# A change to a kernel

A Trainium2 kernel in Tile for eight cores. Each change is traced through the code before it is run; then its result is given, and at the end why.

## The inputs

From the reference program:

~~~python
D_MODEL = 1024
BATCH = 1
SEQ = 512
DEPTH = 1
N_HEADS = 8
HEAD_DIM = 64
N_KV = 2
GQA = N_HEADS // N_KV
CMP_BLOCK = 32
CMP_STRIDE = 16
SLC_BLOCK = 64
N_SLC = 16
WINDOW = 512
Q_BLOCK = 128
SLC_Q_BLOCK = 64
FORCE_SCORE = 1e4
SCALE = 1.0 / math.sqrt(HEAD_DIM)
CONV_WIDTH = D_MODEL
CONV_K = 3
D_FF = 4 * D_MODEL
EPS = 1e-6
NEG_INF = -1e30
QW = N_HEADS * HEAD_DIM
KVW = N_KV * HEAD_DIM
SPLITS = (QW, KVW, KVW, KVW, KVW, KVW, KVW, 3 * N_HEADS,
          CONV_WIDTH, CONV_WIDTH, CONV_WIDTH, D_MODEL, D_MODEL)
PROJ_WIDTH = sum(SPLITS)
SPLIT_POINTS = tuple(int(v) for v in np.cumsum(SPLITS)[:-1])
kernel_name = "hybrid_nsa_shortconv_gated_block"
_drawn_inputs = setup_float32
def setup_float32(seed: int = 0) -> dict:
    key = jax.random.key(0)
    ks = jax.random.split(key, 16)
    nrm = jax.random.normal
    L = DEPTH
    return {
        "x": nrm(ks[0], (BATCH, SEQ, D_MODEL), jnp.float32),
        "norm1_g": 1.0 + 0.1 * nrm(ks[1], (L, D_MODEL), jnp.float32),
        "w_in": nrm(ks[2], (L, D_MODEL, PROJ_WIDTH), jnp.float32) * D_MODEL ** -0.5,
        "q_norm_g": 1.0 + 0.1 * nrm(ks[3], (L, HEAD_DIM), jnp.float32),
        "k_norm_g": 1.0 + 0.1 * nrm(ks[4], (L, 3, HEAD_DIM), jnp.float32),
        "cmp_pos_k": 0.1 * nrm(ks[5], (L, CMP_BLOCK, HEAD_DIM), jnp.float32),
        "cmp_pos_v": 0.1 * nrm(ks[6], (L, CMP_BLOCK, HEAD_DIM), jnp.float32),
        "w_cmp_k": nrm(ks[7], (L, CMP_BLOCK * HEAD_DIM, HEAD_DIM), jnp.float32) * (CMP_BLOCK * HEAD_DIM) ** -0.5,
        "w_cmp_v": nrm(ks[8], (L, CMP_BLOCK * HEAD_DIM, HEAD_DIM), jnp.float32) * (CMP_BLOCK * HEAD_DIM) ** -0.5,
        "conv_w": nrm(ks[9], (L, CONV_K, CONV_WIDTH), jnp.float32) * CONV_K ** -0.5,
        "w_branch_a": nrm(ks[10], (L, QW, D_MODEL), jnp.float32) * QW ** -0.5,
        "w_branch_b": nrm(ks[11], (L, CONV_WIDTH, D_MODEL), jnp.float32) * CONV_WIDTH ** -0.5,
        "w_out": nrm(ks[12], (L, D_MODEL, D_MODEL), jnp.float32) * D_MODEL ** -0.5,
        "norm2_g": 1.0 + 0.1 * nrm(ks[13], (L, D_MODEL), jnp.float32),
        "w_up": nrm(ks[14], (L, D_MODEL, D_FF), jnp.float32) * D_MODEL ** -0.5,
        "w_down": nrm(ks[15], (L, D_FF, D_MODEL), jnp.float32) * D_FF ** -0.5,
    }
def setup_float32(seed=0):
    import zlib
    import numpy as np
    out = dict(_drawn_inputs(seed))
    spreads = {}
    factors = {'q_norm_g': 3.747, 'k_norm_g': 4.887, 'cmp_pos_k': 8.0}
    for name, (base, spread) in spreads.items():
        noise = np.random.default_rng([zlib.crc32(name.encode()), seed]).standard_normal(out[name].shape)
        drawn = base * np.exp(spread * noise) if base else spread * noise
        out[name] = __import__('jax').numpy.asarray(drawn.astype(out[name].dtype))
    for name, factor in factors.items():
        out[name] = (out[name] * factor).astype(out[name].dtype)
    return out
def setup_inputs():
    return {k: jnp.asarray(v).astype(jnp.bfloat16) for k, v in setup_float32(0).items()}
~~~

## The kernel

This version passes the check below. Parts that the changes do not touch are left out, as marked.

~~~python
import numpy as np
from concourse import bass, mybir
from concourse.kernels.custom_comms.operand import DstId, get_peer_info, remote_transfer
from concourse.masks import make_identity
from concourse.libnrt import PhysicalAddress, logical_to_physical_core_id
BF = mybir.dt.bfloat16
F = mybir.dt.float32
ALU = mybir.AluOpType
ACT = mybir.ActivationFunctionType
POOL = mybir.EngineType.Pool
EPS = 1e-6
NEG = -1e30
def input_shard_spec():
    quad = ("core_b", "hbm")
    return {
        "w_branch_a": (None, None, quad),
        "w_branch_b": (None, None, quad),
        "w_out": (None, None, quad),
        "w_up": (None, None, quad),
        "w_down": (None, quad, None),
    }
def rank_addr(arm, r):
    base = arm.logical - arm.logical % 8
    return PhysicalAddress.from_phys(logical_to_physical_core_id(base + r), node_id=arm.node_id_4)
def transfer(arm, r, src, dst, sem, mask=None):
    pa = rank_addr(arm, r)
    reach = get_peer_info(arm.pa, pa).peer_dma_mask
    return remote_transfer(
        dst_ids=[DstId(rid=pa.rid, pnc=pa.pnc)],
        dma_engine_mask=reach if mask is None else mask & reach,
        remote_sem=sem.sem,
        src=src,
        dst=dst,
    )
def a2a_masks(arm):
    masks = {}
    far = [r for r in range(8) if get_peer_info(arm.pa, rank_addr(arm, r)).peer_dma_mask != 0xFFFF]
    near = [r for r in range(8) if r not in far]
    reach = get_peer_info(arm.pa, rank_addr(arm, far[0])).peer_dma_mask
    fe = [e for e in range(16) if reach >> e & 1]
    ne = [e for e in range(16) if e not in fe]
    for n, r in enumerate(far):
        masks[r] = 1 << fe[2 * n] | 1 << fe[2 * n + 1]
    for n, r in enumerate(near):
        masks[r] = 1 << ne[2 * n] | 1 << ne[2 * n + 1]
    return masks
def consts():
    p = np.arange(128)[:, None]
    j = np.arange(512)[None, :] - 384
    d = np.where(j <= p, (j - p).astype(np.float64), NEG)
    t = 128 * np.arange(4)[None, :, None] + np.arange(128)[:, None, None]
    ce = 16 * np.arange(32)[None, None, :] + 31
    dc = np.where((t >= ce) & (ce < 512), -(t - ce).astype(np.float64), NEG).reshape(128, 128)
    slopes = np.broadcast_to(2.0 ** -(np.arange(8) + 1.0)[None, :], (128, 8))
    valid = (np.arange(128) >= 31).astype(np.float64)[:, None]
    return np.concatenate([d, dc, slopes, valid], axis=1).astype(np.float32)
def near_masks(arm, ranks):
    per = 16 // len(ranks)
    return {r: ((1 << per) - 1) << per * n for n, r in enumerate(ranks)}
def kernel(tc, ins, outs):
# ... lines 61 to 65 left out
    NCST = 512 + 128 + 8 + 1
# ... lines 67 to 72 left out
    ) as tf, tc.sbuf_pool(name="th", bufs=4) as th:
        with tc.manual_schedule():
            def T(shape, name, dt=BF, tag=None):
                return sb.tile(shape, dt, name=name, tag=tag or name)
            def TF(name):
                return tf.tile([128, 512], F, name=name, tag="f")
            def TH(name, shape=(128, 512)):
                return th.tile(list(shape), BF, name=name, tag="h")
            def bankS(name, shape=(128, 512), dt=F):
                return pss_.tile(list(shape), dt, name=name, tag="s")
            def bankT(name, shape=(128, 512), dt=F):
                return pst_.tile(list(shape), dt, name=name, tag="t")
            def fill(name, shape=(128, 512), dt=F):
                return psc_.tile(list(shape), dt, name=name, tag="c")
            def bankX(name, shape=(128, 512), dt=F):
                return psx_.tile(list(shape), dt, name=name, tag="x")
            def bankO(name, shape=(128, 512), dt=F):
                return pso_.tile(list(shape), dt, name=name, tag="o")
# ... lines 91 to 94 left out
            for _ in range(5):
                nc.tensor.matmul(warm[:], lhsT=ones[:, 0:128], rhs=ones[:], start=True, stop=True)
            def keep_warm(name, src, n):
                w = bankS(name)
                p = src.shape[0]
                for _ in range(n):
                    nc.tensor.matmul(w[:, 0 : src.shape[1]], lhsT=ones[0:p, 0:128], rhs=src, start=True, stop=True)
            def rows(ap):
                return ap.rearrange("(k p) n -> p k n", p=128)
            def kvcols(p, b):
                return rows(w_in[:, bass.ds((p // 4) * 64 + (512 + 128 * b), 64)])
# ... lines 106 to 123 left out
            pidv = nc.vector.partition_id()
            pidg = nc.gpsimd.partition_id()
            ident = T([128, 128], "ident")
            make_identity(nc, ident[:])
            onef = T([128, 1], "onef", F)
            nc.gpsimd.memset(onef[:], 1.0)
            epsT = T([128, 1], "epsT", F)
            nc.gpsimd.memset(epsT[:], EPS)
            blk = T([128, 128], "blk")
            nc.gpsimd.memset(blk[:], 0.0)
            for h in (0, 64):
                nc.gpsimd.memset(blk[h : h + 64, h : h + 64], 1.0 / 64)
            nc.gpsimd.dma_start(out=sr[0:3, 0:64], in_=ins["k_norm_g"][0])
            nc.gpsimd.dma_start(out=sr[3:4, 0:64], in_=ins["q_norm_g"][:, :])
            pos = T([32, 128], "pos")
            for s, pn in enumerate(("cmp_pos_k", "cmp_pos_v")):
                nc.gpsimd.dma_start(out=pos[:, 64 * s : 64 * s + 64], in_=ins[pn][0])
            nc.gpsimd.dma_start(out=hr[:], in_=ins["norm2_g"][0].rearrange("(k p) -> k p", p=128))
            nc.gpsimd.dma_start(out=cw[:], in_=ins["conv_w"][0][:, bass.ds((pidg % 4) * 256, 256)])
            wcmp = T([128, 32, 128], "wcmp")
            nc.gpsimd.memset(wcmp[0:64, :, 64:128], 0.0)
            nc.gpsimd.memset(wcmp[64:128, :, 0:64], 0.0)
            for s, b in ((0, 0), (1, 1)):
                nc.sync.dma_start(out=wk[:, :, s, :], in_=kvcols(pid, b))
            cst = T([128, NCST], "cst", F)
            nc.sync.dma_start(out=cst[:], in_=tab[:])
            for s, b in enumerate((3, 5)):
                nc.sync.dma_start(out=wv[:, :, 64 * s : 64 * s + 64], in_=kvcols(pid, b))
            nc.sync.dma_start(out=wvg[:], in_=rows(w_in[:, 1280:1304]))
            wcv = T([128, 8, 3, 256], "wcv")
            def load_wcv(b):
                nc.sync.dma_start(out=wcv[:, :, b, :], in_=rows(w_in[:, bass.ds((pid % 4) * 256 + (1304 + 1024 * b), 256)]))
            load_wcv(1)
            for s, (wn, pn) in enumerate((("w_cmp_k", "cmp_pos_k"), ("w_cmp_v", "cmp_pos_v"))):
                h = 64 * s
                nc.sync.dma_start(out=wcmp[h : h + 64, :, h : h + 64], in_=ins[wn][0].rearrange("(l d) o -> d l o", d=64))
            load_wcv(0)
            load_wcv(2)
            wg = T([128, 2, 8, 256], "wg")
            for b in (1, 0):
                nc.sync.dma_start(out=wg[:, b], in_=rows(w_in[:, bass.ds((pid % 4) * 256 + (4376 + 1024 * b), 256)]))
            wb = T([128, 8, 256], "wb")
            wa = T([128, 4, 256], "wa")
            wo = T([128, 8, 256], "wo")
            wu = T([128, 8, 1024], "wu")
            wd = T([128, 8, 4, 256], "wd")
            nc.sync.dma_start(out=wb[:], in_=rows(ins["w_branch_b"][0]))
            nc.sync.dma_start(out=wa[:], in_=rows(ins["w_branch_a"][0]))
            nc.sync.dma_start(out=wo[:], in_=rows(ins["w_out"][0]))
            def load_wu(k):
                nc.sync.dma_start(out=wu[:, k : k + 2, :], in_=rows(ins["w_up"][0][128 * k : 128 * k + 256, :]))
            load_wu(0)
            load_wu(2)
            u = T([128, 2, 258], "u")
            vc = T([32, 64], "vc")
            nc.gpsimd.memset(vc[:], 0.0)
            ZT = [T([128, 4, 256], f"ZT{c}") for c in range(2)]
            OT = T([128, 4, 256], "OT")
            MX = [T([128, 4, 2, 128], f"MX{c}") for c in range(2)]
            XP = [T([128, 4, 2, 128], f"XP{c}") for c in range(2)]
            DR = [[T([128, 256], f"DR{s}{h}") for h in range(2)] for s in range(4)]
            fin = [[T([128, 4, 256], f"fin{t}{g}") for g in range(2)] for t in range(2)]
            coll = tc.collective(
                replica_groups=[list(range(8))],
                shared_outs=[ZT[0][:], ZT[1][:], OT[:], MX[0][:], MX[1][:], XP[0][:], XP[1][:], fin[0][0][:], fin[0][1][:], fin[1][0][:], fin[1][1][:]]
                + [DR[s][h][:] for s in (1, 2, 3) for h in range(2)],
                sems=18,
            )
            cc = coll.__enter__()
            semZ0, semZ1, semO, semM0, semM1, semX0, semX1, semL, *semFD = cc.sems
            semZ = (semZ0, semZ1)
            semF, semD = [semFD[0:2], semFD[2:4]], semFD[4:]
            def send(transfers, src, block=False):
                engines = 0
                for t in transfers:
                    engines |= t.dma_engine_mask
                cc.remote_dma_fused(transfers, local_sem=semL)
                cc.wait_inc(semL, bin(engines).count("1"), acquire_for_writing=[src], block_collective=block)
            g1f = T([128, 8], "g1f", F)
            svf = T([128, 4], "svf", F)
            hf = T([128, 16], "hf", F)
            gT = bankX("gT", (128, 8), BF)
            nc.tensor.transpose(gT[:], gr[:], ident[0:8, 0:8])
            nc.vector.tensor_copy(g1f[:], gT[:])
            xg = T([128, 8, 514], "xg")
            nc.gpsimd.memset(xg[:, :, 0:2], 0.0)
            ssq = T([128, 4], "ssq", F)
            dump = tf.tile([128, 1024], BF, name="dump", tag="f")
            ps_k, ps_q = bankS("ps_k"), bankS("ps_q")
            ps_kc = None
            def turn_x(t):
                xt = bankT(f"xt{t}", (128, 8, 128), BF)
                for k in range(8):
                    nc.tensor.transpose(xt[:, k, :], xn[:, t, 128 * k : 128 * k + 128], ident[:])
                nc.vector.tensor_tensor(xg[:, :, 2 + 128 * t : 130 + 128 * t], xt[:], g1f[:].unsqueeze(2).to_broadcast([128, 8, 128]), ALU.mult)
                nc.scalar.activation(dump[:], xn[:, t, :], ACT.Square, accum_out=ssq[:, t : t + 1])
            def proj(ps, w, t):
                for k in range(8):
                    nc.tensor.matmul(ps[:, 128 * t : 128 * t + 128], lhsT=w(k), rhs=xg[:, k, 2 + 128 * t : 130 + 128 * t], start=k == 0, stop=k == 7)
# ... lines 223 to 268 left out
            def norm_sum(pn, s2):
                nc.tensor.matmul(pn[:], lhsT=blk[:], rhs=s2[:], start=True, stop=False)
                nc.tensor.matmul(pn[:], lhsT=ones[:, 0:128], rhs=De[:].rearrange("p t q -> p (t q)"), start=False, stop=True)
            def kc_part(ks):
                for k in ks:
                    nc.tensor.matmul(ps_kc[:], lhsT=wk[:, k, 0:2, :], rhs=xg[:, k, 2:514], start=k == 0, stop=k == 7)
# ... lines 275 to 319 left out
            def qk(i, b):
                n = 128 * (i + 1)
                h = 64 * b
                psss[i, b] = bankS(f"pss{i}{b}")
                nc.tensor.matmul(
                    psss[i, b][:, 0:n], lhsT=qn[h : h + 64, 128 * i : 128 * i + 128], rhs=kn[h : h + 64, 0:n], start=True, stop=True
                )
            def smax(i, b):
                n = 128 * (i + 1)
                sss[i, b] = TF(f"ss{i}{b}")
                nc.vector.tensor_tensor_reduce(
                    out=sss[i, b][:, 0:n], in0=psss[i, b][:, 0:n], in1=Bm[:, 512 - n : 512], scale=-1.0, scalar=3e38,
                    op0=ALU.add, op1=ALU.min, accum_out=nms[i][:, b : b + 1],
                )
            def pexp(i, b):
                n = 128 * (i + 1)
                nc.scalar.activation(
                    Ps[i][:, b, :], sss[i, b][:, 0:n], ACT.Exp, bias=nms[i][:, b : b + 1], scale=-1.0, accum_out=la[:, b, i : i + 1]
                )
            psv = {}
            v = T([128, 4, 132], "v")
            def vproj(i):
                if i % 2 == 0:
                    psv[i // 2] = bankO(f"psv{i // 2}", (128, 2, 132))
                for k in range(8):
                    nc.tensor.matmul(
                        psv[i // 2][:, i % 2, 0:131], lhsT=xg[:, k, 2 + 128 * i : 130 + 128 * i], rhs=wv[:, k, 0:131], start=k == 0, stop=k == 7
                    )
            def vout(i):
                nc.scalar.activation(v[:, i, 0:131], psv[i // 2][:, i % 2, 0:131], ACT.Copy, scale=rT[:, i : i + 1])
            oT = T([64, 512], "oT")
            oc = T([128, 4, 64], "oc", F)
            o_r = T([128, 4, 64], "o_r")
# ... lines 353 to 355 left out
            def turn(i):
                n = 128 * (i + 1)
                ptts[i] = bankT(f"ptt{i}", (128, 2 * n), BF)
                for j in range(2 * (i + 1)):
                    nc.tensor.transpose(
                        ptts[i][:, 128 * j : 128 * j + 128], Ps[i][:].rearrange("p b n -> p (b n)")[:, 128 * j : 128 * j + 128], ident[:]
                    )
                PTs[i] = T([128, 2 * n], f"PT{i}")
            def turn_v(i):
                n = 128 * (i + 1)
                nc.vector.tensor_copy(PTs[i][:], ptts[i][:])
            def pv(i):
                for b in range(2):
                    for kt in range(i + 1):
                        j = b * (i + 1) + kt
                        nc.tensor.matmul(
                            pso[:, i, 64 * b : 64 * b + 64], lhsT=PTs[i][:, 128 * j : 128 * j + 128], rhs=v[:, kt, 64 * b : 64 * b + 64],
                            start=kt == 0, stop=kt == i,
                        )
            def combine(*tiles):
                to = {}
                for i in tiles:
                    to[i] = T([128, 64], f"to{i}", F)
                    nc.vector.scalar_tensor_tensor(to[i][:], pso[:, i, 0:64], la[:, 0, i : i + 1], oc[:, i, :], ALU.mult, ALU.add)
                for i in tiles:
                    nc.vector.scalar_tensor_tensor(o_r[:, i, :], pso[:, i, 64:128], la[:, 1, i : i + 1], to[i][:], ALU.mult, ALU.add)
            def turn_o(i):
                otr = bankT(f"otr{i}", (64, 128), BF)
                nc.tensor.transpose(otr[:], o_r[:, i, :], ident[:])
                nc.scalar.copy(oT[:, 128 * i : 128 * i + 128], otr[:])
            c1 = T([128, 2, 258], "c1")
            c1r = T([128, 2, 258], "c1r")
            b0 = TH("b0", (128, 2, 256))
            bb = T([128, 2, 256], "bb")
            zT = T([128, 2, 256], "zT")
            pcv = {}
            def conv(b, ct, ks):
                n0 = 2 if b == 0 else 0
                if ks[0] == 0:
                    if b:
                        pcv[b, ct] = {(1, 0): fill, (1, 1): bankS, (2, 0): bankS, (2, 1): bankX}[b, ct](f"pscv{b}{ct}", (128, 258))
                    elif ct == 0:
                        both = bankS("pscv0", (128, 2, 256))
                        pcv[0] = both
                        pcv[0, 0], pcv[0, 1] = both[:, 0], both[:, 1]
                for k in ks:
                    nc.tensor.matmul(pcv[b, ct][:], lhsT=wcv[:, k, b, 128 * ct : 128 * ct + 128], rhs=xo[:, k, n0:258], start=k == 0, stop=k == 7)
            def conv_c(ct):
                nc.scalar.copy(c1[:, ct, :], pcv[1, ct][:])
                nc.gpsimd.tensor_tensor(c1r[:, ct, :], c1[:, ct, :], r2o[:], ALU.mult)
            def conv_u(ct):
                nc.vector.tensor_tensor(u[:, ct, :], pcv[2, ct][:], c1r[:, ct, :], ALU.mult)
            dg = T([128, 2, 3, 128], "dg")
            def taps(ct):
                for t in range(3):
                    nc.tensor.matmul(psy[:, ct, :], lhsT=dg[:, ct, t, :], rhs=u[:, ct, t : t + 256], start=t == 0, stop=t == 2)
            def z_out(ct):
                nc.vector.tensor_tensor(zT[:, ct, :], psy[:, ct, :], bb[:, ct, :], ALU.mult)
                gather(zT[:, ct, :], ZT[ct], semZ[ct])
            lo4, hi4, all8 = range(4), range(4, 8), range(8)
            pcs = T([128, 1], "pcs", F)
            kc1 = T([128, 32], "kc1")
            kc2 = T([64, 32], "kc2")
            kcl = T([64, 32], "kcl", F)
            kcr = T([64, 32], "kcr", F)
            kcn = T([64, 32], "kcn")
# ... lines 422 to 426 left out
            AX = mybir.AxisListType.X
            xo = T([128, 8, 258], "xo")
            row0g = (pidg // 4) * 256
            nc.gpsimd.tensor_copy(xo[:], xg[:, :, bass.ds(row0g, 258)])
            qk(3, 0)
            qk(3, 1)
            nc.gpsimd.tensor_copy(rBo[:], rB[:, bass.ds(row0g, 256)])
            nc.gpsimd.tensor_copy(r2o[:], r2[:, bass.ds(row0g, 258)])
            for ct in range(2):
                for t in range(3):
                    nc.gpsimd.tensor_scalar(dg[:, ct, t, :], ident[:], hf[:, 8 + 4 * ct + t : 9 + 4 * ct + t], None, ALU.mult)
            smax(3, 0)
            nc.vector.tensor_tensor(kcv[:, 0:512], ps_kc[:], rB[:], ALU.mult)
# ... lines 440 to 449 left out
            smax(2, 1)
            psc = bankX("psc", (128, 33))
            for l in range(32):
                nc.tensor.matmul(psc[:], lhsT=wcmp[:, l, :], rhs=kcv[:, l : l + 513 : 16], start=l == 0, stop=l == 31)
# ... lines 454 to 456 left out
            nc.vector.tensor_copy(pcs[:], psc[:, 32:33])
            nc.vector.tensor_scalar(kc1[:], psc[:, 0:32], pcs[:], None, ALU.add)
            nc.vector.tensor_tensor(kc2[:], kc1[0:64, :], kc1[0:64, :], ALU.mult)
            turn(3)
            smax(1, 0)
            pkc = bankX("pkc", (64, 32))
            nc.tensor.matmul(pkc[:], lhsT=blk[0:64, 0:64], rhs=kc2[:], start=True, stop=True)
            nc.scalar.activation(kcl[:], pkc[:], ACT.Ln, bias=epsT[0:64, :])
# ... lines 465 to 468 left out
            vproj(2)
            pvc = bankX("pvc", (32, 128), BF)
            nc.tensor.transpose(pvc[:], kc1[:], ident[:])
            nc.vector.scalar_tensor_tensor(kcn[:], kc1[0:64, :], svf[0:64, 2:3], kcr[:], ALU.mult, ALU.mult)
            nc.vector.tensor_copy(vc[0:31, :], pvc[0:31, 64:128])
            turn_v(3)
            pexp(1, 0)
            pexp(1, 1)
            conv(1, 0, lo4)
            qk(0, 1)
            pcc = bankX("pcc", (128, 4, 32))
            for i in range(4):
                nc.tensor.matmul(pcc[:, i, :], lhsT=qn[0:64, 128 * i : 128 * i + 128], rhs=kcn[:], start=True, stop=True)
            turn(2)
            smax(0, 0)
            smax(0, 1)
            vproj(3)
            nc.vector.tensor_tensor(sc[:], pcc[:], Bc[:], ALU.add)
            nc.vector.tensor_reduce(mc[:], sc[:], AX, ALU.max)
            turn_v(2)
            nc.vector.tensor_tensor(sc[:], sc[:], mc[:].unsqueeze(2).to_broadcast([128, 4, 32]), ALU.subtract)
            pexp(0, 0)
            pexp(0, 1)
            vout(2)
            vout(3)
            nc.scalar.activation(Pc[:], sc[:], ACT.Exp)
            nc.scalar.activation(ge[:].rearrange("p b i -> p i b"), v[:, :, 128:131], ACT.Exp, scale=-1.0)
            turn(1)
            turn_v(1)
            conv(1, 0, hi4)
            conv_c(0)
            turn(0)
            turn_v(0)
            ptc = bankX("ptc", (32, 512), BF)
            for i in range(4):
                nc.tensor.transpose(ptc[:, 128 * i : 128 * i + 128], Pc[:, i, :], ident[:])
            nc.vector.reciprocal(la[:], la[:])
            nc.vector.tensor_reduce(lc[:], Pc[:], AX, ALU.add)
            nc.vector.tensor_scalar(gs[:], ge[:], 1.0, None, ALU.add)
            nc.vector.reciprocal(lc[:], lc[:])
            nc.vector.tensor_copy(PTc[:], ptc[:])
            nc.vector.reciprocal(gs[:], gs[:])
            conv(1, 1, lo4)
            nc.vector.tensor_tensor(gs[:, 0, 0:1], gs[:, 0, 0:1], cst[:, 648:649], ALU.mult)
            nc.vector.scalar_tensor_tensor(la[:], la[:], 1e30, gs[:, 1:3, :], ALU.min, ALU.mult)
            nc.vector.scalar_tensor_tensor(lc[:], lc[:], 1e30, gs[:, 0, :], ALU.min, ALU.mult)
            pso = bankO("pso", (128, 4, 128))
            pv(3)
            pv(2)
            pco = bankX("pco", (128, 4, 64))
            for i in range(4):
                nc.tensor.matmul(pco[:, i, :], lhsT=PTc[:, 128 * i : 128 * i + 128], rhs=vc[:], start=True, stop=True)
            pv(1)
            pv(0)
            nc.vector.tensor_tensor(oc[:], pco[:], lc[:].unsqueeze(2).to_broadcast([128, 4, 64]), ALU.mult)
            conv(1, 1, hi4)
            conv_c(1)
            combine(3, 2)
            conv(0, 0, lo4)
            xtq = bankX("xtq", (128, 2, 2, 128), BF)
            for t in range(2):
                for ct in range(2):
                    nc.tensor.transpose(xtq[:, t, ct, :], xnq[:, t, 128 * ct : 128 * ct + 128], ident[:])
            turn_o(3)
            turn_o(2)
            combine(1, 0)
            nc.vector.tensor_copy(xTq[:], xtq[:])
            conv(0, 0, hi4)
            turn_o(1)
            turn_o(0)
            zero = T([128, 1], "zero", F)
            nc.gpsimd.tensor_scalar(zero[:], la[:, 0, 0:1], 0.0, None, ALU.mult)
            def gather(src, dst, sem):
                for arm in tc.SwitchCoreId([POOL], n=128):
                    me = arm.logical % 8
                    quad = [me - me % 4 + s for s in range(4)]
                    masks = near_masks(arm, quad)
                    send([transfer(arm, r, src, dst[:, me % 4], sem, masks[r]) for r in quad], src)
            for arm in tc.SwitchCoreId([POOL], n=128):
                me = arm.logical % 8
                masks = a2a_masks(arm)
                h = 64 * (me % 2)
                send(
                    [transfer(arm, r, oT[:, 256 * (r // 4) : 256 * (r // 4) + 256], OT[h : h + 64, me // 2, :], semO, masks[r]) for r in range(8)],
                    oT[:],
                )
            nc.gpsimd.tensor_copy(wu[0:1, 4:7:2, 0], oT[0:1, 0:2])
            load_wu(4)
            load_wu(6)
            sg, psg, gt = {}, {}, {}
            def gate(b, t, cts=(0, 1)):
                if cts[0] == 0:
                    psg[b, t] = bankS(f"psg{b}{t}", (128, 2, 128))
                for ct in cts:
                    for k in range(8):
                        nc.tensor.matmul(
                            psg[b, t][:, ct, :], lhsT=wg[:, b, k, 128 * ct : 128 * ct + 128], rhs=xo[:, k, 2 + 128 * t : 130 + 128 * t],
                            start=k == 0, stop=k == 7,
                        )
            def gate_out(b, t):
                gt[b, t] = TH(f"gt{b}{t}", (128, 2, 128))
                nc.vector.tensor_tensor(
                    gt[b, t][:], psg[b, t][:], rBo[:, 128 * t : 128 * t + 128].unsqueeze(1).to_broadcast([128, 2, 128]), ALU.mult
                )
                sg[b, t] = T([128, 2, 128], f"sg{b}{t}")
                nc.scalar.activation(sg[b, t][:], gt[b, t][:], ACT.Sigmoid, bias=zero[:])
            conv(0, 1, all8)
            nc.scalar.copy(b0[:], pcv[0][:])
            nc.gpsimd.tensor_tensor(bb[:], b0[:], rBo[:].unsqueeze(1).to_broadcast([128, 2, 256]), ALU.mult)
            conv(2, 0, all8)
            conv_u(0)
            conv(2, 1, all8)
            conv_u(1)
            psy = fill("psy", (128, 2, 256))
            taps(0)
            z_out(0)
            gate(1, 0, [0])
            taps(1)
            z_out(1)
            gate(1, 0, [1])
            gate_out(1, 0)
            nc.gpsimd.tensor_copy(wd[0:1, 0, 1:4, 0], zT[0:1, 1, 0:3])
            gate(0, 0)
            cc.wait_inc(semO, 16, acquire=[OT[:]])
            for ct in range(2):
                cc.wait_inc(semZ[ct], 16, acquire=[ZT[ct][:]])
            qs = pid % 4
            flip = {0: qs, 1: (pid + 1 + 2 * (pid % 2)) % 4, 2: (pid + 2) % 4, 3: (3 + 3 * qs) % 4}
            def load_wd(h, slots):
                for s in slots:
                    nc.sync.dma_start(
                        out=wd[:, h : h + 4, s, :], in_=rows(ins["w_down"][0][128 * h : 128 * h + 512, bass.ds(flip[s] * 256, 256)])
                    )
            load_wd(0, (3, 2, 1))
            ma = T([128, 2, 2, 128], "ma")
            mb = T([128, 2, 2, 128], "mb")
            mxs = T([128, 2, 2, 128], "mxs")
            psB, psA = {}, {}
            def branch_b(t):
                psB[t] = bankT(f"psB{t}", (128, 2, 128))
                for ct in range(2):
                    for k in (0, 2, 4, 6, 1, 3, 5, 7):
                        nc.tensor.matmul(
                            psB[t][:, ct, :], lhsT=wb[:, k, 128 * ct : 128 * ct + 128], rhs=ZT[k % 2][:, k // 2, 128 * t : 128 * t + 128],
                            start=k == 0, stop=k == 7,
                        )
            def branch_a(t):
                psA[t] = (bankO, fill)[t](f"psA{t}", (128, 2, 128))
                for ct in range(2):
                    for k in range(4):
                        nc.tensor.matmul(
                            psA[t][:, ct, :], lhsT=wa[:, k, 128 * ct : 128 * ct + 128], rhs=OT[:, k, 128 * t : 128 * t + 128],
                            start=k == 0, stop=k == 3,
                        )
            def mix_a(t):
                nc.vector.tensor_tensor(ma[:, t], psA[t][:], sg[0, t][:], ALU.mult)
            def mix_b(t):
                nc.vector.tensor_tensor(mb[:, t], psB[t][:], sg[1, t][:], ALU.mult)
                nc.vector.tensor_tensor(mxs[:, t], ma[:, t], mb[:, t], ALU.add)
                gather(mxs[:, t], MX[t], (semM0, semM1)[t])
            def scale_wu(ks):
                for k in ks:
                    nc.vector.tensor_scalar(wu[:, k, :], wu[:, k, :], hf[:, k : k + 1], None, ALU.mult)
            scale_wu((0, 1))
            gate_out(0, 0)
            branch_a(0)
            gate(1, 1)
            mix_a(0)
            gate_out(1, 1)
            scale_wu((2, 3))
            branch_b(0)
            mix_b(0)
            gate(0, 1)
            gate_out(0, 1)
            branch_a(1)
            branch_b(1)
            scale_wu((4,))
            mix_a(1)
            mix_b(1)
            keep_warm("warm2", ones[:], 2)
            scale_wu((5, 6))
            for t in range(2):
                cc.wait_inc((semM0, semM1)[t], 16, acquire=[MX[t][:]])
            xq = T([128, 2, 2, 128], "xq")
            xr = T([128, 2, 256], "xr", F)
            pxr = {}
            def pxr_turn(t):
                pxr[t] = fill(f"pxr{t}", (128, 256), BF)
                for ct in range(2):
                    nc.tensor.transpose(pxr[t][:, 128 * ct : 128 * ct + 128], xq[:, t, ct, :], ident[:])
                nc.vector.tensor_copy(xr[:, t, :], pxr[t][:])
            for t in range(2):
                psY = (bankX, bankO)[t](f"psY{t}", (128, 2, 128))
                for ct in range(2):
                    for m in range(4):
                        for ci in range(2):
                            nc.tensor.matmul(
                                psY[:, ct, :], lhsT=wo[:, 2 * m + ci, 128 * ct : 128 * ct + 128], rhs=MX[t][:, m, ci, :],
                                start=m == 0 and ci == 0, stop=m == 3 and ci == 1,
                            )
                nc.vector.tensor_tensor(xq[:, t], psY[:], xTq[:, t], ALU.add)
                if t == 0:
                    scale_wu((7,))
                    keep_warm("warm3", ones[:], 2)
                    pxr_turn(0)
                gather(xq[:, t], XP[t], (semX0, semX1)[t])
            nc.gpsimd.tensor_copy(wd[0:1, 4, :, 0], xq[0:1, 1, 0, 0:4])
            nc.gpsimd.tensor_copy(wd[0:1, 0, 0, 0:1], xq[0:1, 1, 0, 0:1])
            load_wd(4, (3, 2, 1))
            load_wd(0, (0,))
            load_wd(4, (0,))
            for t in range(2):
                cc.wait_inc((semX0, semX1)[t], 16, acquire=[XP[t][:]])
            hid = T([128, 2, 8, 128], "hid")
            sq2 = T([128, 2, 4, 2, 128], "sq2")
            rr = T([128, 2], "rr", F)
            def up(t, f):
                psU = (bankT, bankS)[t](f"psU{t}{f}", (128, 4, 128))
                for c4 in range(4):
                    ft = 4 * f + c4
                    for k in range(8):
                        nc.tensor.matmul(
                            psU[:, c4, :], lhsT=wu[:, k, 128 * ft : 128 * ft + 128], rhs=XP[t][:, k // 2, k % 2, :], start=k == 0, stop=k == 7
                        )
                rl = TH(f"rl{t}{f}", (128, 4, 128))
                nc.scalar.activation(rl[:], psU[:], ACT.Relu)
                nc.vector.tensor_tensor(hid[:, t, 4 * f : 4 * f + 4, :], rl[:], rl[:], ALU.mult)
            def row_scale(t):
                psR = bankX(f"psR{t}", (128, 1))
                for k in range(8):
                    nc.tensor.matmul(psR[:], lhsT=sq2[:, t, k // 2, k % 2, :], rhs=ones[:, 0:1], start=k == 0, stop=k == 7)
                nc.vector.tensor_scalar(rr[:, t : t + 1], psR[:], EPS, None, ALU.add)
                nc.vector.reciprocal(rr[:, t : t + 1], rr[:, t : t + 1])
            banks = [bankS, bankT, fill]
            count = [0]
            def down(t, s):
                psD = banks[count[0] % 3](f"psD{t}{s}", (128, 256))
                count[0] += 1
                for ft in range(8):
                    nc.tensor.matmul(psD[:], lhsT=hid[:, t, ft, :], rhs=wd[:, ft, s, :], start=ft == 0, stop=ft == 7)
                return psD
            def down_send(t, s):
                psD = down(t, s)
                dsd = T([128, 256], f"dsd{t}{s}")
                nc.scalar.activation(dsd[:], psD[:], ACT.Copy, scale=rr[:, t : t + 1])
                for arm in tc.SwitchCoreId([POOL], n=128):
                    me = arm.logical % 8
                    send([transfer(arm, me ^ s, dsd[:], DR[s][t][:], semD[3 * t + 3 - s])], dsd[:])
            fo = T([128, 2, 256], "fo")
            def reduce_in(t, s):
                cc.wait_inc(semD[3 * t + 3 - s], 16, acquire=[DR[s][t][:]])
                nc.vector.tensor_tensor(xr[:, t, :], xr[:, t, :], DR[s][t][:], ALU.add)
            def finish(t, psD0):
                nc.vector.scalar_tensor_tensor(fo[:, t, :], psD0[:], rr[:, t : t + 1], xr[:, t, :], ALU.mult, ALU.add)
                for arm in tc.SwitchCoreId([POOL], n=128):
                    me = arm.logical % 8
                    reach = get_peer_info(arm.pa, rank_addr(arm, 0)).peer_dma_mask
                    eng = [e for e in range(16) if reach >> e & 1][:8]
                    send([transfer(arm, 0, fo[:, t, :], fin[t][me // 4][:, me % 4, :], semF[t][me // 4], sum(1 << e for e in eng))], fo[:, t, :], block=t == 1)
            nc.vector.tensor_tensor(sq2[:, 0], XP[0][:], XP[0][:], ALU.mult)
            up(0, 0)
            nc.vector.tensor_tensor(sq2[:, 1], XP[1][:], XP[1][:], ALU.mult)
            pxr_turn(1)
            up(0, 1)
            row_scale(0)
            up(1, 0)
            row_scale(1)
            up(1, 1)
            for s in (3, 2, 1):
                down_send(0, s)
# ... lines 739 to 749 left out
            for arm in tc.SwitchCoreId([POOL, mybir.EngineType.SP], n=128):
                if arm.logical % 8 == 0:
                    for t in range(2):
                        for g in range(2):
                            r0 = 256 * g + 128 * t
                            cc.wait_inc(semF[t][g], 32, acquire=[fin[t][g][:]])
                            nc.sync.dma_start(out=out[r0 : r0 + 128, :], in_=fin[t][g][:].rearrange("p q n -> p (q n)"))
            coll.__exit__(None, None, None)
~~~

## The check

Each version is built for the chip and then run in the instruction-level simulator with its race detector on. The run must end, and the outputs must be finite and agree with the reference within bounds. A version can fail by a data race, a semaphore race, a deadlock, NaN or inf, wrong values, a read of memory that it has not written, or a refusal by the build. The simulator fills memory that was never written with NaN and refuses most reads of bytes that still belong to an earlier tile. Tile gives a tile its slot at its first write; tiles of one tag take their slots in the order in which the code first writes them, while other ready work may be reordered; a deadlock over slots is found when the kernel is built.

## Change 1, to the kernel above

~~~diff
--- before.py
+++ after.py
@@ -157,8 +157,8 @@
             for s, (wn, pn) in enumerate((("w_cmp_k", "cmp_pos_k"), ("w_cmp_v", "cmp_pos_v"))):
                 h = 64 * s
                 nc.sync.dma_start(out=wcmp[h : h + 64, :, h : h + 64], in_=ins[wn][0].rearrange("(l d) o -> d l o", d=64))
+            load_wcv(2)
             load_wcv(0)
-            load_wcv(2)
             wg = T([128, 2, 8, 256], "wg")
             for b in (1, 0):
                 nc.sync.dma_start(out=wg[:, b], in_=rows(w_in[:, bass.ds((pid % 4) * 256 + (4376 + 1024 * b), 256)]))
@@ -177,7 +177,7 @@
             u = T([128, 2, 258], "u")
             vc = T([32, 64], "vc")
             nc.gpsimd.memset(vc[:], 0.0)
-            ZT = [T([128, 4, 256], f"ZT{c}") for c in range(2)]
+            ZT = [T([128, 4, 2, 128], f"ZT{t}") for t in range(2)]
             OT = T([128, 4, 256], "OT")
             MX = [T([128, 4, 2, 128], f"MX{c}") for c in range(2)]
             XP = [T([128, 4, 2, 128], f"XP{c}") for c in range(2)]
@@ -385,34 +385,45 @@
                 nc.scalar.copy(oT[:, 128 * i : 128 * i + 128], otr[:])
             c1 = T([128, 2, 258], "c1")
             c1r = T([128, 2, 258], "c1r")
-            b0 = TH("b0", (128, 2, 256))
-            bb = T([128, 2, 256], "bb")
-            zT = T([128, 2, 256], "zT")
+            zT = T([128, 2, 2, 128], "zT")
+            yz = T([128, 2, 2, 128], "yz", F, tag="wq")
             pcv = {}
-            def conv(b, ct, ks):
-                n0 = 2 if b == 0 else 0
-                if ks[0] == 0:
-                    if b:
-                        pcv[b, ct] = {(1, 0): fill, (1, 1): bankS, (2, 0): bankS, (2, 1): bankX}[b, ct](f"pscv{b}{ct}", (128, 258))
-                    elif ct == 0:
-                        both = bankS("pscv0", (128, 2, 256))
-                        pcv[0] = both
-                        pcv[0, 0], pcv[0, 1] = both[:, 0], both[:, 1]
-                for k in ks:
-                    nc.tensor.matmul(pcv[b, ct][:], lhsT=wcv[:, k, b, 128 * ct : 128 * ct + 128], rhs=xo[:, k, n0:258], start=k == 0, stop=k == 7)
-            def conv_c(ct):
-                nc.scalar.copy(c1[:, ct, :], pcv[1, ct][:])
-                nc.gpsimd.tensor_tensor(c1r[:, ct, :], c1[:, ct, :], r2o[:], ALU.mult)
-            def conv_u(ct):
-                nc.vector.tensor_tensor(u[:, ct, :], pcv[2, ct][:], c1r[:, ct, :], ALU.mult)
             dg = T([128, 2, 3, 128], "dg")
-            def taps(ct):
-                for t in range(3):
-                    nc.tensor.matmul(psy[:, ct, :], lhsT=dg[:, ct, t, :], rhs=u[:, ct, t : t + 256], start=t == 0, stop=t == 2)
-            def z_out(ct):
-                nc.vector.tensor_tensor(zT[:, ct, :], psy[:, ct, :], bb[:, ct, :], ALU.mult)
-                gather(zT[:, ct, :], ZT[ct], semZ[ct])
-            lo4, hi4, all8 = range(4), range(4, 8), range(8)
+            psy = {}
+            halves = {0: (0, 130), 1: (130, 258)}
+            def conv(b, t, cts=(0, 1)):
+                a, e = halves[t]
+                if b == 0:
+                    a = 2 + 128 * t
+                if cts[0] == 0:
+                    bank = fill if (b, t) == (1, 0) else bankX if (b, t) == (2, 1) else bankS
+                    pcv[b, t] = bank(f"pscv{b}{t}", (128, 2, e - a))
+                for ct in cts:
+                    for k in range(8):
+                        nc.tensor.matmul(pcv[b, t][:, ct, :], lhsT=wcv[:, k, b, 128 * ct : 128 * ct + 128], rhs=xo[:, k, a:e], start=k == 0, stop=k == 7)
+            def conv_c(t):
+                a, e = halves[t]
+                nc.scalar.copy(c1[:, :, a:e], pcv[1, t][:])
+            def conv_r(t):
+                a, e = halves[t]
+                nc.gpsimd.tensor_tensor(c1r[:, :, a:e], c1[:, :, a:e], r2o[:, a:e].unsqueeze(1).to_broadcast([128, 2, e - a]), ALU.mult)
+            def conv_u(t):
+                a, e = halves[t]
+                nc.vector.tensor_tensor(u[:, :, a:e], pcv[2, t][:], c1r[:, :, a:e], ALU.mult)
+            def taps(t):
+                psy[t] = fill(f"psy{t}", (128, 2, 128))
+                for ct in range(2):
+                    for d in range(3):
+                        nc.tensor.matmul(
+                            psy[t][:, ct, :], lhsT=dg[:, ct, d, :], rhs=u[:, ct, 128 * t + d : 128 * t + d + 128], start=d == 0, stop=d == 2
+                        )
+            def y_out(t):
+                nc.vector.tensor_tensor(
+                    yz[:, t], psy[t][:], rBo[:, 128 * t : 128 * t + 128].unsqueeze(1).to_broadcast([128, 2, 128]), ALU.mult
+                )
+            def z_out(t):
+                nc.vector.tensor_tensor(zT[:, t], pcv[0, t][:], yz[:, t], ALU.mult)
+                gather(zT[:, t], ZT[t], semZ[t])
             pcs = T([128, 1], "pcs", F)
             kc1 = T([128, 32], "kc1")
             kc2 = T([64, 32], "kc2")
@@ -474,7 +485,7 @@
             turn_v(3)
             pexp(1, 0)
             pexp(1, 1)
-            conv(1, 0, lo4)
+            conv(1, 0, [0])
             qk(0, 1)
             pcc = bankX("pcc", (128, 4, 32))
             for i in range(4):
@@ -495,8 +506,9 @@
             nc.scalar.activation(ge[:].rearrange("p b i -> p i b"), v[:, :, 128:131], ACT.Exp, scale=-1.0)
             turn(1)
             turn_v(1)
-            conv(1, 0, hi4)
+            conv(1, 0, [1])
             conv_c(0)
+            conv_r(0)
             turn(0)
             turn_v(0)
             ptc = bankX("ptc", (32, 512), BF)
@@ -508,7 +520,7 @@
             nc.vector.reciprocal(lc[:], lc[:])
             nc.vector.tensor_copy(PTc[:], ptc[:])
             nc.vector.reciprocal(gs[:], gs[:])
-            conv(1, 1, lo4)
+            conv(2, 0, [0])
             nc.vector.tensor_tensor(gs[:, 0, 0:1], gs[:, 0, 0:1], cst[:, 648:649], ALU.mult)
             nc.vector.scalar_tensor_tensor(la[:], la[:], 1e30, gs[:, 1:3, :], ALU.min, ALU.mult)
             nc.vector.scalar_tensor_tensor(lc[:], lc[:], 1e30, gs[:, 0, :], ALU.min, ALU.mult)
@@ -521,10 +533,9 @@
             pv(1)
             pv(0)
             nc.vector.tensor_tensor(oc[:], pco[:], lc[:].unsqueeze(2).to_broadcast([128, 4, 64]), ALU.mult)
-            conv(1, 1, hi4)
-            conv_c(1)
+            conv(2, 0, [1])
             combine(3, 2)
-            conv(0, 0, lo4)
+            conv(0, 0, [0])
             xtq = bankX("xtq", (128, 2, 2, 128), BF)
             for t in range(2):
                 for ct in range(2):
@@ -533,7 +544,8 @@
             turn_o(2)
             combine(1, 0)
             nc.vector.tensor_copy(xTq[:], xtq[:])
-            conv(0, 0, hi4)
+            conv_u(0)
+            conv(0, 0, [1])
             turn_o(1)
             turn_o(0)
             zero = T([128, 1], "zero", F)
@@ -552,9 +564,6 @@
                     [transfer(arm, r, oT[:, 256 * (r // 4) : 256 * (r // 4) + 256], OT[h : h + 64, me // 2, :], semO, masks[r]) for r in range(8)],
                     oT[:],
                 )
-            nc.gpsimd.tensor_copy(wu[0:1, 4:7:2, 0], oT[0:1, 0:2])
-            load_wu(4)
-            load_wu(6)
             sg, psg, gt = {}, {}, {}
             def gate(b, t, cts=(0, 1)):
                 if cts[0] == 0:
@@ -572,26 +581,26 @@
                 )
                 sg[b, t] = T([128, 2, 128], f"sg{b}{t}")
                 nc.scalar.activation(sg[b, t][:], gt[b, t][:], ACT.Sigmoid, bias=zero[:])
-            conv(0, 1, all8)
-            nc.scalar.copy(b0[:], pcv[0][:])
-            nc.gpsimd.tensor_tensor(bb[:], b0[:], rBo[:].unsqueeze(1).to_broadcast([128, 2, 256]), ALU.mult)
-            conv(2, 0, all8)
-            conv_u(0)
-            conv(2, 1, all8)
+            conv(1, 1, [0])
+            taps(0)
+            y_out(0)
+            z_out(0)
+            conv(1, 1, [1])
+            conv_c(1)
+            conv_r(1)
+            nc.gpsimd.tensor_copy(wu[0:1, 4:7:2, 0], zT[0:1, 0, 0, 0:2])
+            load_wu(4)
+            load_wu(6)
+            conv(2, 1)
             conv_u(1)
-            psy = fill("psy", (128, 2, 256))
-            taps(0)
-            z_out(0)
-            gate(1, 0, [0])
+            gate(1, 0)
+            gate_out(1, 0)
+            gate(0, 0)
+            gate_out(0, 0)
             taps(1)
-            z_out(1)
-            gate(1, 0, [1])
-            gate_out(1, 0)
-            nc.gpsimd.tensor_copy(wd[0:1, 0, 1:4, 0], zT[0:1, 1, 0:3])
-            gate(0, 0)
+            y_out(1)
             cc.wait_inc(semO, 16, acquire=[OT[:]])
-            for ct in range(2):
-                cc.wait_inc(semZ[ct], 16, acquire=[ZT[ct][:]])
+            cc.wait_inc(semZ[0], 16, acquire=[ZT[0][:]])
             qs = pid % 4
             flip = {0: qs, 1: (pid + 1 + 2 * (pid % 2)) % 4, 2: (pid + 2) % 4, 3: (3 + 3 * qs) % 4}
             def load_wd(h, slots):
@@ -599,7 +608,6 @@
                     nc.sync.dma_start(
                         out=wd[:, h : h + 4, s, :], in_=rows(ins["w_down"][0][128 * h : 128 * h + 512, bass.ds(flip[s] * 256, 256)])
                     )
-            load_wd(0, (3, 2, 1))
             ma = T([128, 2, 2, 128], "ma")
             mb = T([128, 2, 2, 128], "mb")
             mxs = T([128, 2, 2, 128], "mxs")
@@ -607,13 +615,13 @@
             def branch_b(t):
                 psB[t] = bankT(f"psB{t}", (128, 2, 128))
                 for ct in range(2):
-                    for k in (0, 2, 4, 6, 1, 3, 5, 7):
+                    for k in range(8):
                         nc.tensor.matmul(
-                            psB[t][:, ct, :], lhsT=wb[:, k, 128 * ct : 128 * ct + 128], rhs=ZT[k % 2][:, k // 2, 128 * t : 128 * t + 128],
+                            psB[t][:, ct, :], lhsT=wb[:, k, 128 * ct : 128 * ct + 128], rhs=ZT[t][:, k // 2, k % 2, :],
                             start=k == 0, stop=k == 7,
                         )
             def branch_a(t):
-                psA[t] = (bankO, fill)[t](f"psA{t}", (128, 2, 128))
+                psA[t] = bankO(f"psA{t}", (128, 2, 128))
                 for ct in range(2):
                     for k in range(4):
                         nc.tensor.matmul(
@@ -623,32 +631,14 @@
             def mix_a(t):
                 nc.vector.tensor_tensor(ma[:, t], psA[t][:], sg[0, t][:], ALU.mult)
             def mix_b(t):
-                nc.vector.tensor_tensor(mb[:, t], psB[t][:], sg[1, t][:], ALU.mult)
-                nc.vector.tensor_tensor(mxs[:, t], ma[:, t], mb[:, t], ALU.add)
+                for ct in range(2):
+                    nc.vector.tensor_tensor(mb[:, t, ct], psB[t][:, ct], sg[1, t][:, ct], ALU.mult)
+                for ct in range(2):
+                    nc.vector.tensor_tensor(mxs[:, t, ct], ma[:, t, ct], mb[:, t, ct], ALU.add)
                 gather(mxs[:, t], MX[t], (semM0, semM1)[t])
-            def scale_wu(ks):
+            def scale_wu(*ks):
                 for k in ks:
                     nc.vector.tensor_scalar(wu[:, k, :], wu[:, k, :], hf[:, k : k + 1], None, ALU.mult)
-            scale_wu((0, 1))
-            gate_out(0, 0)
-            branch_a(0)
-            gate(1, 1)
-            mix_a(0)
-            gate_out(1, 1)
-            scale_wu((2, 3))
-            branch_b(0)
-            mix_b(0)
-            gate(0, 1)
-            gate_out(0, 1)
-            branch_a(1)
-            branch_b(1)
-            scale_wu((4,))
-            mix_a(1)
-            mix_b(1)
-            keep_warm("warm2", ones[:], 2)
-            scale_wu((5, 6))
-            for t in range(2):
-                cc.wait_inc((semM0, semM1)[t], 16, acquire=[MX[t][:]])
             xq = T([128, 2, 2, 128], "xq")
             xr = T([128, 2, 256], "xr", F)
             pxr = {}
@@ -657,7 +647,8 @@
                 for ct in range(2):
                     nc.tensor.transpose(pxr[t][:, 128 * ct : 128 * ct + 128], xq[:, t, ct, :], ident[:])
                 nc.vector.tensor_copy(xr[:, t, :], pxr[t][:])
-            for t in range(2):
+            def out_proj(t):
+                cc.wait_inc((semM0, semM1)[t], 16, acquire=[MX[t][:]])
                 psY = (bankX, bankO)[t](f"psY{t}", (128, 2, 128))
                 for ct in range(2):
                     for m in range(4):
@@ -666,21 +657,33 @@
                                 psY[:, ct, :], lhsT=wo[:, 2 * m + ci, 128 * ct : 128 * ct + 128], rhs=MX[t][:, m, ci, :],
                                 start=m == 0 and ci == 0, stop=m == 3 and ci == 1,
                             )
-                nc.vector.tensor_tensor(xq[:, t], psY[:], xTq[:, t], ALU.add)
-                if t == 0:
-                    scale_wu((7,))
-                    keep_warm("warm3", ones[:], 2)
-                    pxr_turn(0)
+                for ct in range(2):
+                    nc.vector.tensor_tensor(xq[:, t, ct], psY[:, ct], xTq[:, t, ct], ALU.add)
                 gather(xq[:, t], XP[t], (semX0, semX1)[t])
-            nc.gpsimd.tensor_copy(wd[0:1, 4, :, 0], xq[0:1, 1, 0, 0:4])
-            nc.gpsimd.tensor_copy(wd[0:1, 0, 0, 0:1], xq[0:1, 1, 0, 0:1])
-            load_wd(4, (3, 2, 1))
-            load_wd(0, (0,))
-            load_wd(4, (0,))
-            for t in range(2):
-                cc.wait_inc((semX0, semX1)[t], 16, acquire=[XP[t][:]])
+            scale_wu(0, 1)
+            branch_a(0)
+            mix_a(0)
+            branch_b(0)
+            mix_b(0)
+            conv(0, 1)
+            z_out(1)
+            cc.wait_inc(semZ[1], 16, acquire=[ZT[1][:]])
+            gate(1, 1)
+            gate_out(1, 1)
+            scale_wu(2, 3)
+            branch_a(1)
+            out_proj(0)
+            gate(0, 1)
+            gate_out(0, 1)
+            scale_wu(4, 5)
+            branch_b(1)
+            pxr_turn(0)
+            mix_a(1)
+            mix_b(1)
+            scale_wu(6, 7)
+            cc.wait_inc(semX0, 16, acquire=[XP[0][:]])
             hid = T([128, 2, 8, 128], "hid")
-            sq2 = T([128, 2, 4, 2, 128], "sq2")
+            sq2 = T([128, 2, 4, 2, 128], "sq2", tag="wk")
             rr = T([128, 2], "rr", F)
             def up(t, f):
                 psU = (bankT, bankS)[t](f"psU{t}{f}", (128, 4, 128))
@@ -725,11 +728,18 @@
                     reach = get_peer_info(arm.pa, rank_addr(arm, 0)).peer_dma_mask
                     eng = [e for e in range(16) if reach >> e & 1][:8]
                     send([transfer(arm, 0, fo[:, t, :], fin[t][me // 4][:, me % 4, :], semF[t][me // 4], sum(1 << e for e in eng))], fo[:, t, :], block=t == 1)
+            up(0, 0)
             nc.vector.tensor_tensor(sq2[:, 0], XP[0][:], XP[0][:], ALU.mult)
-            up(0, 0)
+            out_proj(1)
+            for h in (0, 4):
+                nc.gpsimd.tensor_copy(wd[0:1, h, :, 0], xq[0:1, 1, 0, 0:4])
+            for s in (3, 2, 1, 0):
+                for h in (0, 4):
+                    load_wd(h, (s,))
+            cc.wait_inc(semX1, 16, acquire=[XP[1][:]])
+            up(0, 1)
+            pxr_turn(1)
             nc.vector.tensor_tensor(sq2[:, 1], XP[1][:], XP[1][:], ALU.mult)
-            pxr_turn(1)
-            up(0, 1)
             row_scale(0)
             up(1, 0)
             row_scale(1)
~~~

### Trace

1. Diff in order.
- `load_wcv(2)` moves before `load_wcv(0)`.
- `ZT` becomes two `[128, 4, 2, 128]` tiles, one per query half.
- The conv helpers go from per channel tile to per half `t`. `b0` (tag h) and `bb` go; `yz` is new, F, tag `wq`; `psy` becomes a dict of fill banks.
- The conv calls are re-placed, and `conv_r` and `conv_u(0)` move.
- The `wu` guard copy now reads `zT`; `load_wu(4)` and `load_wu(6)` come later.
- The waits on `semZ` are split.
- `load_wd(0, (3, 2, 1))` and its guard go; all `wd` loads now follow `xq`.
- `branch_b` is reindexed and `psA1` moves to bankO.
- `mix_b` and the `xq` addition are split by `ct`.
- The output projection becomes `out_proj(t)`, with the M waits inside it. `keep_warm` calls go.
- `sq2` takes tag `wk`, and `up`/`out_proj` interleave.

2. Do the halves cover every column? `halves = {0: (0, 130), 1: (130, 258)}`. For b=1,2: t=0 reads `xo` 0:130 and t=1 reads 130:258, widths 130 and 128. For b=0, `a = 2 + 128 * t` gives 2:130 and 130:258, both 128. `taps(0)` with d=0..2 reads u 0:128, 1:129, 2:130, all written by `conv_u(0)`. `taps(1)` reads 128:256 up to 130:258: columns 128 and 129 come from `conv_u(0)`, the rest from `conv_u(1)`, traced before `taps(1)`. `c1` and `c1r` use the same a:e. No unwritten column is read.

3. Is the arithmetic unchanged? Before, z = psy * (pcv0 * rBo). Now `yz` = psy * rBo in float32 and `zT` = pcv[0,t] * yz. This is the same product with fewer bf16 roundings. `conv_u` keeps pcv2 * (c1 * r2o). Each vector operation has one PSUM input (`psy[t]`, `pcv[0, t]`, `pcv[2, t]`), so the Trainium skill's limit of one PSUM tensor input is kept. `conv_r` on Pool has only SBUF operands.

4. Do PSUM groups disturb one another? `pscv20` is [128,2,130] float32, 1040 bytes, within a 2 KiB bank. In `conv`, ct=0 runs k=0..7 to its end before ct=1 starts. The Trainium skill states that a first matmul clears bits and not data, so the completed ct=0 values stay. `conv(1, 0, [0])` and `[1]` are separated by other work, but the ct=0 group is closed after k=7. `psy[t]` has the same form, three taps per ct.

5. Tag s, possible slot deadlock. Order after the pss tiles: pscv20, pscv00, pscv11, psg10, psg00, pscv01, psg11, psg01, then psU1. The pool line is left out, but `ps_k, ps_q` are both bankS and are held together while proj fills them, which suggests at least two slots. With two: pscv20 in slot A, pscv00 in B; pscv11 needs A, freed by `conv_u(0)`, traced before `conv(1, 1, [0])`. `conv_u(0)` needs c1r 0:130, from `conv_c(0)` and `conv_r(0)` much earlier. psg10 needs B, freed by `z_out(0)`, also earlier. psg00 needs A, freed by `conv_c(1)`. pscv01 needs B, freed by `gate_out(1, 0)`; psg11 needs A, freed by `gate_out(0, 0)`; psg01 needs B, freed by `z_out(1)`. Every release precedes its need in the code, so no cycle forms.

6. Other banks, taken at one slot each. Tag c: pscv10 (read by `conv_c(0)`), psy0 (`y_out(0)`), psy1 (`y_out(1)`), pxr0, pxr1, then psD. Tag x: xtq (copied to `xTq`), pscv21 (`conv_u(1)`), psY0 (`xq` addition), psR. Tag o: pso (`combine`), psA0 (`mix_a(0)`, before `branch_a(1)`), psA1 (`mix_a(1)`), psY1 in `out_proj(1)` afterwards. Tag t: otr, psB0 (`mix_b(0)`), psB1 (`mix_b(1)`), psU00. One slot is enough in each.

7. Could `yz` under tag `wq` or `sq2` under `wk` overwrite live weights? `wk` is read in `kc_part`, whose result `kcv` uses before the compression matmuls; `sq2[:, 0]` is written after `up(0, 0)`. `wq`'s declaration and reads are in lines left out; the projection into `ps_q` precedes `qn`, which `qk` uses long before `y_out(0)`. Tile makes the first write of the new holder wait for all accessors of the old. `sq2` is 4 KiB and `yz` 2 KiB per partition; `bb` left, so growth is small whatever the tag's old size.

8. Does the gather layout match? `gather(zT[:, t], ZT[t], semZ[t])` sends [128,2,128] into `dst[:, me % 4]`, also [128,2,128]. `branch_b` reads `ZT[t][:, k // 2, k % 2, :]`: k=0 is sender 0, ct 0; k=3 is sender 1, ct 1; k=7 is sender 3, ct 1. Row block k of `wb` is channel 128k = 256*(k//2)+128*(k%2), which agrees.

9. Semaphore counts. `near_masks` over four ranks gives 16//4=4 engines each; four senders give 16 on `semZ[t]`, `semM` and `semX`. `semO`: eight senders at two engines each, 16. Each of these is waited on once. `semL` stays one send followed by one wait, on Pool.

10. Can waits cross between cores? Order per core: send O, send Z0, wait O, wait Z0, send M0, send Z1, wait Z1, wait M0, send X0, send M1, wait X0, wait M1, send X1, wait X1. Each wait follows the matching send, identically on all cores. Send Z1 needs `y_out(1)` and `conv(0, 1)`, neither needing a peer's Z1. Send M1 needs `branch_b(1)`, after wait Z1. No circular wait.

11. Were waits lost with moved blocks? `semZ[1]` is acquired before `branch_b(1)`; `semM` inside `out_proj`; X0 before `up(0, 0)` and X1 before `up(1, 0)` and `sq2[:, 1]`. `sg[0,0]` and `sg[1,0]` are written before `mix_a(0)` and `mix_b(0)`; `sg[1,1]` and `sg[0,1]` before `mix_a(1)` and `mix_b(1)`. `pxr_turn(0)` follows `out_proj(0)` and `pxr_turn(1)` follows `out_proj(1)`.

12. Weights. `wu[0:1, 4:7:2, 0]` is [1,2], as is `zT[0:1, 0, 0, 0:2]`, written by `z_out(0)`. The loads then overwrite those cells, ahead of `scale_wu(4, 5)` and `scale_wu(6, 7)`; k=0..7 are each scaled once before `up(0, 0)`. For `wd`, h in (0,4) and s in (3,2,1,0) give eight loads covering [8,4] blocks, and the guard copies cells [1,4] from `xq`, ready after `out_proj(1)`. `down` reads later.

13. Are removed names still called? `lo4`, `hi4`, `all8` and `b0` have no remaining printed use; lines 422 to 449 are partly left out. `gather` is defined before `z_out(0)` is called.

14. Nothing failing was found. The riskiest new access is `taps(0)` and `z_out(0)` holding pscv00 while pscv11 is allocated in tag s, closed by `conv_u(0)` placed before `conv(1, 1, [0])`. The remaining doubt is the unseen pool sizes and the `wq` declaration. The forecast is a pass.

Verdict before the run: it passes the check (chance of passing: 80 in 100).

### Result

The version passed the check.

## Why change 1 passed

A near version deadlocked:

~~~text
concourse.bass_interp.DeadlockException: Deadlock detected!
Tile pxr0_2308 (needed by I-2309, InstMatmult from kernel.py::648) is waiting for a slot of tag 'c' of pool 'psC' (bufs=1); all of that tag's slots are held by psA1_1982.
If the tiles on a line above must be live at the same time, raise bufs= for their tag or give some of them another tag.
Core 0, ins I-2310, InstMatmult from kernel.py::648 deadlocked waiting for instruction I-2309, InstMatmult from kernel.py::648 to start in instruction I-2310
Core 0, ins I-2311, InstTensorCopy from kernel.py::649 deadlocked waiting for instruction I-2309, InstMatmult from kernel.py::648 to complete in instruction I-2311
[cut]
~~~

From that version to this one:

~~~diff
--- before.py
+++ after.py
@@ -622,5 +622,5 @@
                         )
             def branch_a(t):
-                psA[t] = (bankO, fill)[t](f"psA{t}", (128, 2, 128))
+                psA[t] = bankO(f"psA{t}", (128, 2, 128))
                 for ct in range(2):
                     for k in range(4):
~~~

The tightest place is tag `c`, reached through `fill`. The message gives it `bufs=1`. The new order traces `branch_a(1)`, `out_proj(0)`, `branch_b(1)`, `pxr_turn(0)`, and only then `mix_a(1)`, the sole reader of `psA[1]`.

With `(bankO, fill)[t]`, `psA1` would hold the one slot of `c` when `pxr0` asks for it. That is the near version's report: `pxr0_2308` waits for a slot held by `psA1_1982`, and the `InstTensorCopy` I-2311 waits for the matmul I-2309. `mix_a(1)` is a `nc.vector` operation written after that copy under `tc.manual_schedule()`, and the Trainium skill calls the VectorE queue strict FIFO. So the release likely sits behind the copy that needs `pxr0`; the message is cut, and its printed lines do not name `mix_a(1)`.

`psA[t] = bankO(f"psA{t}", (128, 2, 128))` breaks the ring. Tag `c` then runs `psy0`, `psy1`, `pxr0`, and `y_out(1)` frees `psy1` earlier. In tag `o`, `mix_a(0)` frees `psA0` before `branch_a(1)`, and `mix_a(1)` comes before `out_proj(1)` takes `psY1`.

In the original kernel `fill` was safe for `psA1`, because `mix_a(1)` stood before `pxr_turn(0)`. The deciding rule, one slot freed only after its holder's last access (here the read in `mix_a(1)`), under the order that `tc.manual_schedule()` fixes, comes from the message and the code.

On a chip. No chip run of this version is shown, and a pass in the simulator leaves that open.

The trace in hindsight. The forecast was right. Step 6 decided it: its tag `c` list has `psy1` then `pxr0` with no `psA1`, and its tag `o` list frees `psA0` by `mix_a(0)` and `psA1` by `mix_a(1)` before `psY1`.

Step 9 is false where it says of `semL` "one send followed by one wait, on Pool": `cc.wait_inc` executes nothing by default, and only `finish(1)`, with `block=t == 1`, makes it a Pool wait.

The pool lines are left out, so steps 5 and 6 rested on guessed slot counts. The message settles one slot for `c`, and the pass settles that tags `s`, `x`, `o`, `t` and the `wq` reuse do not fail in this check.

To carry over. When a reorder delays the reader of a tile in a one-slot tag under `tc.manual_schedule()`, check whether the tag's next tile is now needed earlier on the engine that runs that reader; if so, the slot can never be freed.
